# A change to a kernel

A Trainium2 kernel in raw Bass. Each change is traced through the code before it is run; then its result is given, and at the end why.

## The inputs

From the reference program:

~~~python
D_MODEL = 2048
BATCH = 1
SEQ = 512
DEPTH = 1
PLE_DIM = 256
D_FF = 4 * D_MODEL
MIX_WIDTH = D_MODEL
HG_WIDTH = MIX_WIDTH // 2
HG_HEAD_DIM = 128
HG_HEADS = HG_WIDTH // HG_HEAD_DIM
GLA_WIDTH = MIX_WIDTH - HG_WIDTH
GLA_HEADS = 4
GLA_DV = GLA_WIDTH // GLA_HEADS
GLA_DK = GLA_DV // 2
GLA_KEY_WIDTH = GLA_HEADS * GLA_DK
GLA_GATE_RANK = 16
GLA_GATE_NORM = 16.0
CONV_WIDTH = 4
CHUNK = 64
EPS = 1e-6
SPLIT_POINTS = (
    HG_WIDTH,
    2 * HG_WIDTH,
    3 * HG_WIDTH,
    4 * HG_WIDTH,
    4 * HG_WIDTH + GLA_KEY_WIDTH,
    4 * HG_WIDTH + 2 * GLA_KEY_WIDTH,
    4 * HG_WIDTH + 2 * GLA_KEY_WIDTH + GLA_WIDTH,
    4 * HG_WIDTH + 2 * GLA_KEY_WIDTH + 2 * GLA_WIDTH,
)
IN_WIDTH = 4 * HG_WIDTH + 2 * GLA_KEY_WIDTH + 2 * GLA_WIDTH + GLA_GATE_RANK
CONV_CH = 2 * GLA_KEY_WIDTH + GLA_WIDTH
kernel_name = "hgrn2_gla_parallel_hybrid"
_drawn_inputs = setup_inputs
def setup_inputs(seed: int = 0) -> dict:
    key = jax.random.key(seed)
    ks = jax.random.split(key, 24)
    f32 = jnp.float32
    def nrm(k, shape, scale):
        return jax.random.normal(k, shape, f32) * scale
    def gain(k, shape):
        return 1.0 + 0.02 * jax.random.normal(k, shape, f32)
    return {
        "x": nrm(ks[0], (BATCH, SEQ, D_MODEL), 1.0),
        "p": nrm(ks[1], (DEPTH, BATCH, SEQ, PLE_DIM), 1.0),
        "g_mix": gain(ks[2], (DEPTH, D_MODEL)),
        "w_in": nrm(ks[3], (DEPTH, D_MODEL, IN_WIDTH), D_MODEL ** -0.5),
        "lb_logits": nrm(ks[4], (DEPTH, HG_WIDTH), 1.0),
        "g_hg_norm": gain(ks[5], (DEPTH, HG_WIDTH)),
        "conv_w": nrm(ks[6], (DEPTH, CONV_WIDTH, CONV_CH), CONV_WIDTH ** -0.5),
        "w_gla_gate": nrm(ks[7], (DEPTH, GLA_GATE_RANK, GLA_KEY_WIDTH), GLA_GATE_RANK ** -0.5),
        "b_gla_gate": nrm(ks[8], (DEPTH, GLA_KEY_WIDTH), 0.1),
        "g_gla_norm": gain(ks[9], (DEPTH, GLA_WIDTH)),
        "w_out": nrm(ks[10], (DEPTH, MIX_WIDTH, D_MODEL), MIX_WIDTH ** -0.5),
        "g_mlp": gain(ks[11], (DEPTH, D_MODEL)),
        "w_up": nrm(ks[12], (DEPTH, D_MODEL, D_FF), D_MODEL ** -0.5),
        "w_down": nrm(ks[13], (DEPTH, D_FF, D_MODEL), D_FF ** -0.5),
        "g_ple": gain(ks[14], (DEPTH, D_MODEL)),
        "w_pg": nrm(ks[15], (DEPTH, D_MODEL, D_MODEL), D_MODEL ** -0.5),
        "w_pp": nrm(ks[16], (DEPTH, PLE_DIM, D_MODEL), PLE_DIM ** -0.5),
        "g_final": gain(ks[17], (D_MODEL,)),
    }
def setup_inputs(seed=0):
    import zlib
    import numpy as np
    out = dict(_drawn_inputs(seed))
    spreads = {}
    factors = {'g_mix': 2.698,
     'g_hg_norm': 88.39,
     'w_gla_gate': 4.88,
     'b_gla_gate': 41.476,
     'g_gla_norm': 93.001,
     'g_mlp': 11.916,
     'g_ple': 200.0,
     'g_final': 22.337,
     'p': 8.0,
     'w_pg': 8.0,
     'w_pp': 8.0}
    for name, (base, spread) in spreads.items():
        noise = np.random.default_rng([zlib.crc32(name.encode()), seed]).standard_normal(out[name].shape)
        drawn = base * np.exp(spread * noise) if base else spread * noise
        out[name] = __import__('jax').numpy.asarray(drawn.astype(out[name].dtype))
    for name, factor in factors.items():
        out[name] = (out[name] * factor).astype(out[name].dtype)
    return out
~~~

## The kernel

This version passes the check below. Parts that the changes do not touch are left out, as marked.

~~~python
import math
from contextlib import ExitStack
import concourse.bass as bass
from concourse import mybir
F32 = mybir.dt.float32
F32R = mybir.dt.float32r
BF16 = mybir.dt.bfloat16
U8 = mybir.dt.uint8
ALU = mybir.AluOpType
ACT = mybir.ActivationFunctionType
ds = bass.ds
P = 128
S = 512
NT = S // P
D = 2048
KT = D // P
HG_HEADS, GLA_HEADS = 8, 4
HEADS = HG_HEADS + GLA_HEADS
HG_W = HG_HEADS * P
GLA_KW = GLA_HEADS * P
GLA_W = GLA_HEADS * 2 * P
RANK = 16
IN_W = 4 * HG_W + 2 * GLA_KW + 2 * GLA_W + RANK
# ... lines 24 to 26 left out
GATE_NORM = 16.0
CONV = 4
LEVELS = 7
EXP_MAX = 85.0
# ... lines 31 to 36 stand in the diff
COL_GV = COL_GK + GLA_KW
COL_GR = COL_GV + GLA_W
COL_CODE = IN_W - P
HG_UNITS, GLA_UNITS = 4, 6
U_HG = 0
U_CODE = U_HG + HG_UNITS * HG_HEADS
U_GLA = U_CODE + 1
U_OUT = U_GLA + GLA_UNITS * GLA_HEADS
# ... lines 45 to 71 left out
class Head:
    def __init__(self, kind, h):
        self.gla = kind == "gla"
        self.h = h
        self.H = HG_HEADS + h if self.gla else h
        self.vt = 2 if self.gla else 1
        self.units = GLA_UNITS if self.gla else HG_UNITS
        self.late = 5 if self.gla else 4
    def before(self, per_hg, per_gla):
        return per_hg * HG_HEADS + per_gla * self.h if self.gla else per_hg * self.h
    def sigmoid(self, what, j=0):
        if self.gla:
            return 2 * HG_HEADS + GLA_UNITS * self.h + (4 if what == "gate" else 0) + j
        return 2 * self.h + (1 if what == "gate" else 0)
    def operands(self):
        return self.sigmoid("conv", 1) if self.gla else self.sigmoid("key")
    def unit(self, j):
        return Unit(U_GLA + j, GLA_UNITS, self.h) if self.gla else Unit(U_HG + j, HG_UNITS, self.h)
class Unit:
    def __init__(self, first, per=0, i=0):
        self.first, self.per, self.i = first, per, i
        self.u = first + per * i
        self.slot = first % 2
        self.turn = first // 2 + per // 2 * i
    def next(self):
        return Unit(self.first + 1, self.per, self.i)
def build(nc, x, p, g_mix, w_in, lb_logits, g_hg_norm, conv_w, w_gla_gate, b_gla_gate, g_gla_norm,
# ... lines 99 to 111 left out
    with ctx:
# ... lines 113 to 119 left out
        u_hi = sb("u_hi", [P, KT, S], F32R)
        u_lo = sb("u_lo", [P, KT, S], F32R)
        w_raw = sb("w_raw", [P, 2, D])
        w_hi = sb("w_hi", [P, 2, D], F32R)
        w_lo = sb("w_lo", [P, 2, D], F32R)
        ident = sb("ident", [P, P])
        ones = sb("ones", [P, P])
# ... lines 127 to 133 left out
        ln_scale_col = sb("ln_scale_col", [P, 1])
# ... lines 135 to 143 left out
        w_gate = y[:, KT - 3, :]
# ... lines 145 to 148 left out
        zq = mx("zq", [P, S])
# ... lines 150 to 167 left out
        x_rs_diag = norm[:, 2, :]
# ... lines 169 to 200 left out
        bank = [ctx.enter_context(nc.psum_tensor(f"bank{i}", [P, S], F32)) for i in range(8)]
        rows_landed, gate_landed, p_landed = sem("rows_landed"), sem("gate_landed"), sem("p_landed")
# ... lines 203 to 212 left out
        pool_step, vec_ps, vec_ready, lb_step, lb_exp = (
            sem("pool_step"), sem("vec_ps"), sem("vec_ready"), sem("lb_step"), sem("lb_exp"))
        w_hi_ready, w_lo_ready = sem("w_hi_ready"), sem("w_lo_ready")
        z_done, z_evac = sem("z_done"), sem("z_evac")
        u_hi_ready, u_lo_ready = sem("u_hi_ready"), sem("u_lo_ready")
# ... lines 218 to 221 left out
        diag_ready, last_squared = sem("diag_ready"), sem("last_squared")
        stat_ps, stat_step, stat_act = sem("stat_ps"), sem("stat_step"), sem("stat_act")
        decay_act, decay_step = sem("decay_act"), sem("decay_step")
        b_ready = sem("b_ready")
        sig_step, sig_act = sem("sig_step"), sem("sig_act")
# ... lines 227 to 257 left out
        def diag_blocks(lv=None):
# ... lines 259 to 264 left out
        def load_rows(engine, half):
# ... lines 266 to 271 left out
            for rows, at, n, src in groups[half::2]:
                engine.dma_start(rows[at:at + n, :], src).then_inc(rows_landed, 16)
# ... lines 274 to 322 left out
        def _(sp):
            def load_x(c):
                sp.dma_start(x_in[:, :, c * S:(c + 1) * S], x_tok[:, :, c * S:(c + 1) * S]).then_inc(x_landed[c], 16)
            def load(unit, src, k, at=0):
                if not isinstance(at, int):
                    sp.compute_val(at * 4)
                if not isinstance(unit.u, int) or unit.u >= 2:
                    sp.wait_ge(w_lo_ready, unit.u - 1)
                sp.dma_start(w_raw[:, unit.slot, :].rearrange("q (k m) -> q k m", k=k), src)\
                    .then_inc(raw_landed[unit.slot], 16)
            def load_hg(hd, j):
                col = (COL_F, COL_Q, COL_I, COL_G)[j] + hd.h * P
                load(hd.unit(j), w_in_k[:, :, ds(col, P)], KT, col)
            def load_square(first, w, i, j):
                col = (2 * i + j) * P
                load(Unit(first + j, 2, i), w[:, :, ds(col, P)], KT, col)
            first = Head("hg", 0)
# ... lines 340 to 356 stand in the diff
            load(Unit(U_CODE), w_in_k[:, :, COL_CODE:IN_W], KT)
            with sp.Fori(0, GLA_HEADS) as i:
                hd = Head("gla", i)
                for j, col in enumerate((COL_GK + i * P, COL_GQ + i * P, COL_GV + i * 2 * P, COL_GV + i * 2 * P + P,
# ... lines 361 to 370 left out
            with sp.Fori(2, KT // 2) as i:
# ... lines 372 to 396 left out
            sp.wait_ge(w_lo_ready, U_DOWN - 1)
            load_down(r21(0), 0, 1, 0, w21_landed)
            store_forms(UPS // 2 - 2)
            for j, rows in ((0, 4), (1, 8), (3, 4), (2, KT), (4, 8), (5, 12), (6, 12)):
                if rows == KT:
                    sp.wait_ge(z_done, U_DOWN)
                else:
                    sp.wait_ge(x_read, rows)
# ... lines 405 to 466 left out
        def _(pool):
            def split_lo(unit):
                pool.wait_ge(w_hi_ready, unit.u + 1)
                pool.wait_ge(w_lo_ready, unit.u)
                pool.tensor_tensor(w_lo[:, unit.slot, :], w_raw[:, unit.slot, :],
                                   w_hi[:, unit.slot, :].bitcast(F32), ALU.subtract).then_inc(w_lo_ready, 1)
            pool.memset(ident[:], 0.0).then_inc(pool_step, 1)
            pool.wait_ge(pool_step, 1)
            pool.affine_select(out=ident[:], in_=ident[:], compare_op=ALU.not_equal, fill=1.0, base=0,
                               pattern=[[-1, P]], channel_multiplier=1).then_inc(pool_step, 1)
            pool.memset(ones[:], 1.0).then_inc(pool_step, 1)
            pool.memset(one_col[:], 1.0).then_inc(pool_step, 1)
            pool.memset(A[:], 0.0).then_inc(pool_step, 1)
            pool.memset(ln_scale_col[:], 2.0 ** -LN_SHIFT).then_inc(pool_step, 1)
            pool.memset(ln_shift_col[:], -LN_SHIFT * math.log(2.0)).then_inc(pool_step, 1)
            pool.memset(scan_mask[:], 1.0).then_inc(pool_step, 1)
            pool.wait_ge(pool_step, 8)
            pool.memset(scan_mask[:, :].rearrange("q (t c) -> q t c", c=P)[:, :, 0:1], 0.0).then_inc(pool_step, 1)
            step = 9
            for lv in range(LEVELS + 1):
# ... lines 487 to 491 left out
                pool.wait_ge(pool_step, step)
                pool.memset(m, 1.0).then_inc(pool_step, 1)
                pool.wait_ge(pool_step, step + 1)
                if diagonal:
                    pool.affine_select(out=m, in_=m, compare_op=ALU.is_equal, fill=0.0, base=0,
                                       pattern=[[0, NT], [-1, P]], channel_multiplier=1).then_inc(pool_step, 1)
                    pool.wait_ge(pool_step, step + 2)
                    pool.tensor_copy(mask_diag[:], m).then_inc(pool_step, 1)
                    step += 3
                    continue
                pool.affine_select(out=m, in_=m, compare_op=ALU.is_ge, fill=0.0, base=0,
                                   pattern=[[0, NT], [-2 * half, n], [0, half]], channel_multiplier=1)\
                    .then_inc(pool_step, 1)
                pool.wait_ge(pool_step, step + 2)
                pool.affine_select(out=m, in_=m, compare_op=ALU.is_ge, fill=0.0, base=half - 1,
                                   pattern=[[0, NT], [2 * half, n], [0, half]], channel_multiplier=-1)\
                    .then_inc(pool_step, 1)
# ... lines 509 to 516 stand in the diff
            pool.wait_ge(xT_stored[KT // 4 - 2], 16)
            pool.memset(kl[:], 0.0).then_inc(pool_step, 1)
            assert step + 2 == POOL_STEPS
            pool.wait_ge(xT_ps, KT)
            pool.wait_ge(x_squared, NT * NT)
            pool.memset(w_gate, 0.0).then_inc(gate_zeroed, 1)
            def gate_weights(hd):
                pool.wait_ge(alpha_ps, hd.h)
                pool.tensor_copy(w_gate_h[:], w_gate[:, ds(hd.h * P, P)]).then_inc(alpha_w, 1)
            def differences(hd):
                for lv in range(LEVELS):
                    if hd.gla and lv == EARLY + 2:
                        split_lo(hd.unit(5))
# ... lines 530 to 533 left out
                    elif lv == 1:
# ... lines 535 to 539 left out
                    pool.tensor_tensor(tmp[:, lv % 2, :].rearrange("q (n c) -> q n c", c=2 << lv), bv, ref,
                                       ALU.subtract).then_inc(diff_ready, 1)
            def square_sum(hd):
                pool.wait_ge(osq_act, 2 * hd.h + 2)
                pool.tensor_tensor(norm[:, 0, :], norm[:, 0, :], norm[:, 1, :], ALU.add).then_inc(osq_ready, 1)
            first = Head("hg", 0)
# ... lines 546 to 552 stand in the diff
                gate_weights(Head("gla", i))
                square_sum(Head("gla", i - 1))
                differences(Head("gla", i))
            for k in range(POOL_Y):
                pool.wait_ge(u_hi_ready, KT + k + 1)
                pool.tensor_tensor(u_lo[:, k, :], y[:, k, :], u_hi[:, k, :].bitcast(F32), ALU.subtract)\
                    .then_inc(u_lo_ready, 1)
            pool.wait_ge(y_ready, HEADS)
            pool.memset(sum_sq[:], 0.0).then_inc(sum_done, 1)
            with pool.Fori(0, KT) as i:
                pool.wait_ge(z_evac, R_OUT + 1 + i)
# ... lines 564 to 576 left out
        def _(act):
            load_rows(act, 1)
            act.preload_act_table_set("natural_log_exp_and_others")
            def split_hi(unit, done):
                if not isinstance(done, int) or done > 0:
                    act.wait_ge(z_done, done)
                act.wait_ge(raw_landed[unit.slot], 16 * unit.turn + 16)
                act.activation(w_hi[:, unit.slot, :], w_raw[:, unit.slot, :], ACT.Copy).then_inc(w_hi_ready, 1)
            def rms_ln_exp(buf, step, count, done, n):
                act.wait_ge(step, count)
# ... lines 587 to 595 left out
            def inverse_1_plus_exp(n, scale, src=None):
                act.activation(ez[:], ez[:] if src is None else src, ACT.Exp, scale=scale).then_inc(sig_act, 1)
# ... lines 598 to 602 left out
            def forget_gate(hd):
                n = hd.before(5, 3)
                act.wait_ge(sig_step, SIG_V * hd.sigmoid("key") + 1)
                act.activation(tmp[:, 2, :], tmp[:, 0, :], ACT.Exp, scale=-1.0).then_inc(decay_act, 1)
                inverse_1_plus_exp(hd.sigmoid("key"), 1.0, tmp[:, 0, :])
                soft_part(n + 1)
                act.activation(tmp[:, 2, :], tmp[:, 2, :], ACT.Ln, bias=one_col[:, :],
                               scale=lb[:, ds(hd.h, 1)]).then_inc(decay_act, 1)
# ... lines 611 to 657 left out
            def iteration(hd, prev):
                def slot(j):
                    split_hi(hd.unit(j + 1), hd.unit(j).u)
                if prev:
                    slot(0)
                    place_cross(prev)
                    place_values(prev)
                    output_gates(prev)
# ... lines 666 to 677 stand in the diff
                    silu(hd, "conv", 1)
                    slot(3)
                level_exps(hd, range(EARLY + 1))
                if hd.gla:
                    silu(hd, "conv", 2)
                slot(hd.late - 1)
                if hd.gla:
                    silu(hd, "conv", 3)
                level_exps(hd, range(EARLY + 1, LEVELS))
                cross_exps(hd)
                if hd.gla:
                    slot(5)
            act.wait_ge(vec_ready, 1)
            for k in range(KT):
# ... lines 692 to 698 stand in the diff
                    act.activation(lb_e[:], lb_e[:], ACT.Exp).then_inc(lb_exp, 1)
                c, t = k // NT, k % NT
                act.wait_ge(x_landed[c], 16)
                if k:
                    act.wait_ge(x_squared, k)
                act.activation(x_square, x_in[:, t, c * S:(c + 1) * S], ACT.Square,
                               accum_out=x_sum[:, k:k + 1]).then_inc(x_squared, 1)
                if k == 0:
# ... lines 707 to 712 stand in the diff
            split_hi(Unit(U_CODE + 1), U_CODE)
            iteration(Head("gla", 0), Head("hg", HG_HEADS - 1))
            with act.Fori(1, GLA_HEADS) as i:
                iteration(Head("gla", i), Head("gla", i - 1))
            last = Head("gla", GLA_HEADS - 1)
            def split_y(tiles):
                for k in tiles:
                    act.activation(u_hi[:, k, :], y[:, k, :], ACT.Copy).then_inc(u_hi_ready, 1)
# ... lines 721 to 736 left out
            act.wait_ge(z_done, U_OUT)
# ... lines 738 to 746 left out
            for k in range(KT):
                if k < KT - 1:
                    act.wait_ge(u_read, (KT - 1) * (GLA_HEADS + KT // 2 - 2) + k + 1)
                if k == 0:
                    act.wait_ge(z_evac, R_MLP - 1)
                if k == KT - 1:
                    act.wait_ge(z_evac, R_MLP)
# ... lines 754 to 767 left out
            def square_up(i):
                act.wait_ge(z_evac, U_MLP + i + 1)
# ... lines 770 to 775 left out
            def down_hi(G, l):
                s, j, i = HUS * G + l, l // 2, l % 2
                if s < 4:
                    act.wait_ge(z_done, U_DOWN - 1 + s // 2)
# ... lines 780 to 940 left out
            act.activation(h[:, 0:KT // 2, t * P:(t + 1) * P], h[:, 0:KT // 2, t * P:(t + 1) * P], ACT.Copy,
                           scale=tok[:, 1, t:t + 1]).then_inc(tok_scaled_act, 1)
        @block.vector
# ... lines 944 to 949 stand in the diff
                v.wait_ge(z_done, unit.u + 1)
                v.tensor_tensor(dst, bank[unit.slot][:, :], rs_u[:], ALU.mult).then_inc(z_evac, 1)
            def mean_square(buf, ps, n, step):
                v.tensor_scalar(buf[0], ps, 1.0 / n, EPS, ALU.mult, ALU.add).then_inc(step, 1)
            def refine(buf, out_, step, n, done, count):
                v.wait_ge(done, count)
                v.tensor_tensor(buf[2], buf[1], buf[1], ALU.mult).then_inc(step, 1)
                v.wait_ge(step, n + 1)
                v.tensor_tensor(buf[2], buf[2], buf[0], ALU.mult).then_inc(step, 1)
                v.wait_ge(step, n + 2)
                v.tensor_scalar(buf[2], buf[2], -0.5, 1.5, ALU.mult, ALU.add).then_inc(step, 1)
                v.wait_ge(step, n + 3)
                v.tensor_tensor(out_, buf[1], buf[2], ALU.mult).then_inc(step, 1)
            norm_bufs = [norm[:, i, :] for i in range(3)]
            norm2_bufs = [norm2[:, i, :] for i in range(3)]
            def stream_mean(n, bufs):
                v.wait_ge(stat_ps, n + 1)
# ... lines 967 to 969 left out
            def refine_inverse(n):
# ... lines 971 to 974 left out
                v.scalar_tensor_tensor(out=inverse, in0=ez[:], scalar=2.0, in1=inverse, op0=ALU.subtract,
# ... lines 976 to 979 left out
                v.wait_ge(sig_step, SIG_V * n)
                v.tensor_scalar(ez[:], z, -EXP_MAX, None, ALU.max).then_inc(sig_step, 1)
            def apply_silu(hd, what, j, z, scale=1.0):
# ... lines 983 to 993 stand in the diff
                    .then_inc(sig_step, 1)
                v.wait_ge(decay_act, hd.before(5, 3) + 5)
                v.scalar_tensor_tensor(out=zf[:], in0=zf[:], scalar=0.0, in1=tmp[:, 1, :],
                                       op0=ALU.min, op1=ALU.subtract).then_inc(decay_step, 1)
                v.wait_ge(decay_step, 2 * hd.h + 1)
                v.tensor_tensor(zf[:], zf[:], tmp[:, 2, :], ALU.add).then_inc(decay_step, 1)
                v.wait_ge(decay_step, 2 * hd.h + 2)
                v.tensor_tensor_scan(b[:], scan_mask[:], zf[:], 0.0, ALU.mult, ALU.add).then_inc(b_ready, 1)
# ... lines 1002 to 1005 left out
            def alpha_out(hd):
                v.wait_ge(decay_act, hd.before(5, 3) + 3)
                v.scalar_tensor_tensor(out=zf[:], in0=zf[:], scalar=0.0, in1=tmp[:, 1, :],
                                       op0=ALU.min, op1=ALU.subtract).then_inc(decay_step, 1)
# ... lines 1010 to 1013 left out
            def conv(hd, i, dst, ct):
                n = (4 * hd.h + i) * 4
                tap = lambda j: vec1[:, ds(ct + V_CONV + 16 * j, 1)]
                v.wait_ge(z_evac, hd.unit((0, 1, 2, 3)[i]).u + 1)
# ... lines 1018 to 1053 left out
            def place_levels(hd, levels):
                for lv in levels:
# ... lines 1056 to 1060 left out
                    v.wait_ge(pool_step, POOL_STEPS)
# ... lines 1062 to 1071 left out
            def place_early(hd):
                diag, used = counted(hd.H + 1), counted(hd.H)
                v.wait_ge(pool_step, POOL_STEPS)
# ... lines 1075 to 1079 left out
            def output_gate(hd):
                for j in range(hd.vt):
                    v.wait_ge(z_evac, hd.unit((4 if hd.gla else 3) + j).u + 1)
# ... lines 1083 to 1087 left out
            def head_output(hd):
# ... lines 1089 to 1091 left out
                for j in range(hd.vt):
# ... lines 1093 to 1100 left out
                    v.tensor_tensor(tile(y, hd.h * 2 + (HG_HEADS + j) if hd.gla else hd.h), norm[:, 2, :],
                                    zg[:, j, :], ALU.mult).then_inc(done, 1)
            def iteration(hd, prev):
                def slot(j):
                    if hd.gla and j == 4:
                        return
                    if hd.gla and j == 5:
                        v.wait_ge(w_lo_ready, hd.unit(5).u + 1)
                    split_lo(hd.unit(j + 1))
                if prev:
                    slot(0)
# ... lines 1112 to 1135 stand in the diff
                if prev:
                    head_output(prev)
                if hd.gla:
                    apply_silu(hd, "conv", 1, zq[:], float(P) ** -0.5)
                    evacuate(hd.unit(2), conv_in[:, CONV - 1:])
                    slot(3)
                v.wait_ge(sig_step, SIG_V * (hd.operands() + 1))
                if not hd.gla:
                    v.wait_ge(z_evac, hd.unit(1).u + 1)
                if prev is None:
                    v.wait_ge(pool_step, POOL_STEPS)
                level_products(hd, range(EARLY + 1))
                if hd.gla:
                    conv(hd, 2, zv[:, 0, :], hd.h * 2 + 8)
                    apply_silu(hd, "conv", 2, zv[:, 0, :])
                    evacuate(hd.unit(3), conv_in[:, CONV - 1:])
                else:
                    evacuate(hd.unit(2), zv[:, 0, :])
                slot(hd.late - 1)
# ... lines 1155 to 1164 left out
                if hd.gla:
                    slot(5)
                    evacuate(hd.unit(5), zg[:, 1, :])
                else:
                    evacuate(hd.unit(3), zg[:, 0, :])
            v.wait_ge(vec_ps, 1)
            v.tensor_copy(vec1[:], bank[1][:, 0:P])
            v.tensor_copy(vec2[:], bank[1][:, P:P + N_VEC2]).then_inc(vec_ready, 1)
            logit = vec2[:, W_LB:W_LB + HG_HEADS]
            for k in range(KT):
                v.wait_ge(xT_ps, k + 1)
                v.tensor_copy(h[:, k, :], bank[2 + k % 6][:, :]).then_inc(xT_copied, 1)
                if k >= 1:
                    split_x = k - 1
                    v.wait_ge(u_hi_ready, split_x + 1)
                    v.scalar_tensor_tensor(out=u_lo[:, split_x, :], in0=h[:, split_x, :],
                                           scalar=vec1[:, V_MIX + split_x:V_MIX + split_x + 1],
                                           in1=u_hi[:, split_x, :].bitcast(F32), op0=ALU.mult,
                                           op1=ALU.subtract).then_inc(u_lo_ready, 1)
                if k == 1:
                    v.wait_ge(vec_ready, 1)
# ... lines 1186 to 1191 stand in the diff
                    v.wait_ge(lb_step, 2)
                    v.tensor_tensor(lb_e[:], lb_e[:], lb_r[:], ALU.mult).then_inc(lb_step, 1)
                    v.wait_ge(lb_step, 3)
                    v.tensor_tensor(lb[:], lb_e[:], lb_e[:], ALU.subtract).then_inc(lb_step, 1)
# ... lines 1196 to 1199 left out
            v.scalar_tensor_tensor(out=u_lo[:, k, :], in0=h[:, k, :], scalar=vec1[:, V_MIX + k:V_MIX + k + 1],
                                   in1=u_hi[:, k, :].bitcast(F32), op0=ALU.mult, op1=ALU.subtract)\
                .then_inc(u_lo_ready, 1)
# ... lines 1203 to 1205 left out
                v.tensor_tensor(x_sum[:, 0:width], x_sum[:, 0:width], x_sum[:, width:2 * width], ALU.add)\
                    .then_inc(x_stat_step, 1)
            v.wait_ge(x_stat_step, 2)
            x_rs_bufs = [x_rs[:, i, :] for i in range(3)]
# ... lines 1210 to 1222 stand in the diff
            with v.Fori(1, GLA_HEADS) as i:
                iteration(Head("gla", i), Head("gla", i - 1))
            last = Head("gla", GLA_HEADS - 1)
            place_levels(last, range(EARLY, LEVELS))
            def split_y(tiles):
                for k in tiles:
                    v.wait_ge(u_hi_ready, KT + k + 1)
                    v.tensor_tensor(u_lo[:, k, :], y[:, k, :], u_hi[:, k, :].bitcast(F32), ALU.subtract)\
# ... lines 1231 to 1233 left out
            split_lo(Unit(U_OUT + 1))
# ... lines 1235 to 1237 left out
            def add_to_h(r, bk, m):
                v.wait_ge(z_done, r + 1)
                v.tensor_tensor(tile(h, m), tile(h, m), bank[bk][:, :], ALU.add).then_inc(z_evac, 1)
# ... lines 1241 to 1254 left out
            def split_h(k, at, n):
                v.wait_ge(u_hi_ready, KT * n + k + 1)
                v.scalar_tensor_tensor(out=u_lo[:, k, :], in0=h[:, k, :], scalar=vec1[:, at + k:at + k + 1],
                                       in1=u_hi[:, k, :].bitcast(F32), op0=ALU.mult, op1=ALU.subtract)\
                    .then_inc(u_lo_ready, 1)
# ... lines 1260 to 1263 left out
            def relu_up(i):
                unit = Unit(U_MLP + i)
                v.wait_ge(z_done, unit.u + 1)
                if i >= 2:
                    v.wait_ge(a_ready, i - 1)
                v.scalar_tensor_tensor(out=relu[:, i % 2, :], in0=bank[unit.slot][:, :], scalar=0.0,
                                       in1=rs_u[:], op0=ALU.max, op1=ALU.mult).then_inc(z_evac, 1)
            def forms_sum(p):
# ... lines 1272 to 1275 left out
                v.tensor_tensor(s1, a22, a21, ALU.subtract).then_inc(sum_step, 1)
# ... lines 1277 to 1283 left out
            def forms_lo(p):
# ... lines 1285 to 1291 left out
                v.tensor_tensor(stage[:, FORM_SUMS:, 1, :], sums[:, :, :], stage[:, FORM_SUMS:, 0, :].bitcast(F32),
                                ALU.subtract).then_inc(form_lo, 1)
# ... lines 1294 to 1300 left out
            def sum_t1(G, i):
                if G:
                    v.wait_ge(half_lo, HUS * G - 1 + i)
                else:
                    v.wait_ge(w_lo_ready, U_DOWN)
# ... lines 1306 to 1320 left out
            def add_products(u):
# ... lines 1322 to 1325 left out
                rows, cols = ((0, 0), (0, 0), (1, 0), (1, 1), (1, 1), (1, 0), (0, 1))[j]
# ... lines 1327 to 1353 left out
            def turn_lo(n):
                v.wait_ge(xg_hi, n + 1)
                k = turn_tile(n)
                v.scalar_tensor_tensor(out=xg(n, 1), in0=bank[2 + n % 2][:, :], scalar=vec1[:, V_PLE + k:V_PLE + k + 1],
                                       in1=xg(n, 0).bitcast(F32), op0=ALU.mult, op1=ALU.subtract).then_inc(xg_lo, 1)
# ... lines 1359 to 1380 left out
            def gate_lo(r, pos):
# ... lines 1382 to 1388 left out
                v.tensor_tensor(lo_half(s), src, hi_half(s).bitcast(F32), ALU.subtract).then_inc(half_lo, 1)
# ... lines 1390 to 1400 left out
            def gate_add(q, t):
                n = NT * q + t
                e, inv = gate_e[:, t, :], gate_inv[:, t % 2, :]
                step = gate_added(q, t) - 4
# ... lines 1405 to 1437 left out
            def row_sum(first, n, step, at):
                sums_of = x_sum[:, :].rearrange("q (a t) -> q a t", t=NT)[:, :, first:first + n]
                for i, width in enumerate((2, 1)):
                    if i:
                        v.wait_ge(step, at + i)
                    v.tensor_tensor(sums_of[:, 0:width, :], sums_of[:, 0:width, :], sums_of[:, width:2 * width, :], ALU.add)\
                        .then_inc(step, 1)
                v.wait_ge(step, at + 2)
# ... lines 1446 to 1448 left out
            for r, (q, tiles) in enumerate(ROUNDS):
                for pos in range(GATE_HUS):
# ... lines 1451 to 1479 left out
                    if r == LAST and pos == 6:
                        v.wait_ge(gained, 14)
                        rows = h[:, :, 0:P]
                        v.tensor_scalar(rows, rows, tok[:, 1, 0:1], None, ALU.mult).then_inc(tok_scaled, 1)
# ... lines 1484 to 1493 left out
            rows = h[:, :, 2 * P:3 * P]
            v.tensor_scalar(rows, rows, tok[:, 1, 2:3], None, ALU.mult).then_inc(tok_scaled, 1)
            rows = h[:, KT // 2:KT, 3 * P:S]
            v.tensor_scalar(rows, rows, tok[:, 1, 3:4], None, ALU.mult).then_inc(tok_scaled, 1)
        @block.tensor
        def _(pe):
            def tri(ps, whi, wlo, xhi, xlo, start, stop, shared=False):
                pe.matmul(ps, whi, xhi, start=start, stop=False, skip_group_check=shared)
                pe.matmul(ps, whi, xlo, start=False, stop=False, skip_group_check=shared)
                return pe.matmul(ps, wlo, xhi, start=False, stop=stop, skip_group_check=shared)
            def wtiles(unit, k, m=0, cols=P):
                at = k * cols + m * P
                return w_hi[:, unit.slot, at:at + P], w_lo[:, unit.slot, at:at + P]
            def product(unit, r, bk, between=(), rows=range(KT), read=None):
                pe.wait_ge(w_lo_ready, unit.u + 1)
                if not isinstance(r, int) or r >= 2:
                    pe.wait_ge(z_evac, r - 1)
                for k in rows:
                    if k in between:
                        between[k]()
                    last = tri(bank[bk][:, :], *wtiles(unit, k), u_hi[:, k, :], u_lo[:, k, :], k == 0, k == KT - 1)
                    if read is not None and k < KT - 1:
                        last.then_inc(read, 1)
                if rows[-1] == KT - 1:
                    last.then_inc(z_done, 1)
            def early_scores(hd):
                pe.wait_ge(sig_step, SIG_V * (hd.operands() + 1))
                if not hd.gla:
                    pe.wait_ge(z_evac, hd.unit(1).u + 1)
                pe.wait_ge(y_ready, hd.H)
                for t in range(NT):
                    last = pe.matmul(bank[2][:, t * P:(t + 1) * P], row(kk, t), row(zq, t), start=True, stop=True)
                last.then_inc(diag_done, 1)
                for lv in range(EARLY):
                    level_scores(hd, lv)
# ... lines 1529 to 1535 left out
            def late_scores(hd):
                pe.wait_ge(level_placed, LEVELS * hd.H + EARLY)
                for lv in range(EARLY, LEVELS):
                    level_scores(hd, lv)
                pe.wait_ge(cross_ready, hd.H + 1)
                pe.wait_ge(cross_placed, hd.H)
                kd, qd = tmp[:, 2, :], tmp[:, 0, :]
                pe.matmul(bank[6][:, 2 * P:3 * P], row(kd, 0), row(qd, 0), start=True, stop=True)
                pe.matmul(bank[6][:, 3 * P:4 * P], row(kd, 2), row(qd, 3), start=True, stop=True)
                pe.matmul(bank[7][:, 0:2 * P], row(kd, 3), qd[:, P:3 * P], start=True, stop=True)
                pe.matmul(bank[7][:, 2 * P:4 * P], row(kd, 1), qd[:, P:3 * P], start=True, stop=True)\
                    .then_inc(cross_done, 1)
            def values(hd):
                if hd.gla:
                    pe.wait_ge(sig_step, SIG_V * (hd.sigmoid("conv", 3) + 1))
                else:
                    pe.wait_ge(z_evac, hd.unit(2).u + 1)
                for v in range(hd.vt):
                    for t in range(NT):
                        last = pe.transpose(bank[2 + v][:, t * P:(t + 1) * P], zv[:, v, t * P:(t + 1) * P], ident[:, :])
                last.then_inc(vT_done, 1)
            def outputs(hd):
                pe.wait_ge(level_placed, LEVELS * (hd.H + 1))
                pe.wait_ge(cross_placed, hd.H + 1)
                pe.wait_ge(v_placed, hd.H + 1)
                for v in range(hd.vt):
                    for t in range(NT):
                        last = pe.matmul(bank[2 + 2 * v][:, t * P:S], V[:, t, v * P:(v + 1) * P],
                                         A[:, t * S:3 * P * t + S], start=(t == 0), stop=(t == NT - 1))
                last.then_inc(o_done, 1)
            def square_sums(hd):
                if isinstance(hd.h, int) and hd.H == HEADS - 1:
                    pe.wait_ge(osq_act, 2 * GLA_HEADS)
                    pe.matmul(bank[3][:, :], ones[:, :], norm[:, 0, :], start=True, stop=False)
                    pe.matmul(bank[3][:, :], ones[:, :], norm[:, 1, :], start=False, stop=True).then_inc(norm_ps, 1)
                    return
                if hd.gla:
                    pe.wait_ge(osq_ready, hd.h + 1)
                else:
                    pe.wait_ge(osq_ready_hg, hd.h + 1)
                pe.matmul(bank[3][:, :], ones[:, :], norm[:, 0, :], start=True, stop=True).then_inc(norm_ps, 1)
            def alpha(hd):
                pe.wait_ge(alpha_w, hd.h + 1)
                pe.wait_ge(z_evac, U_CODE + 1)
                pe.wait_ge(level_placed, LEVELS * hd.H)
                pe.matmul(bank[5][:, :], w_gate_h[:, :], code, start=True, stop=True).then_inc(alpha_ps, 1)
# ... lines 1582 to 1601 stand in the diff
                        early_scores(hd)
                late_scores(hd)
            pe.wait_ge(rows_landed, 16 * 9)
            pe.wait_ge(pool_step, 2)
            pe.transpose(bank[1][:, 0:P], rows1, ident[:, :])
            pe.transpose(bank[1][:, P:P + N_VEC2], rows2[0:N_VEC2, :], ident[0:N_VEC2, 0:N_VEC2]).then_inc(vec_ps, 1)
            def x_tile(k):
                pe.wait_ge(x_landed[k // 4], 16)
                if k >= 6:
                    pe.wait_ge(xT_copied, k - 5)
                for t in range(NT):
# ... lines 1613 to 1631 stand in the diff
            last = Head("gla", GLA_HEADS - 1)
            def y_tile(k):
                def run():
                    if k == 1:
                        values(last)
                    if k == 4:
                        outputs(last)
                    if k == 12:
                        square_sums(last)
                    if k < POOL_Y:
                        pe.wait_ge(u_lo_ready, KT + k + 1)
                    else:
                        pe.wait_ge(y_lo_ready, k - POOL_Y + 1)
                return run
            others, own = range(KT - 2), range(KT - 2, KT)
            first, second = (Unit(U_OUT), U_OUT, U_OUT % 2), (Unit(U_OUT + 1), U_OUT + 1, (U_OUT + 1) % 2)
            product(*first, {k: y_tile(k) for k in others}, others)
            product(*second, (), others)
# ... lines 1650 to 1655 left out
            def h_tile(k):
                def run():
                    if k == 10:
                        stream_sum(1)
                    pe.wait_ge(u_lo_ready, KT + POOL_Y + k + 1)
                return run
            def turn_h(k):
                def run():
                    if k >= 2:
                        pe.wait_ge(h_placed, k - 1)
                    for t in range(NT):
                        last = pe.transpose(bank[3 + k % 2][:, t * P:(t + 1) * P], h[:, k, t * P:(t + 1) * P], ident[:, :])
                    last.then_inc(h_turned, 1)
                return run
            for i in range(UPS):
                unit = Unit(U_MLP + i)
                between = ()
                if i == 0:
                    between = {k: h_tile(k) for k in range(KT)}
                elif 4 <= i < 4 + KT:
                    between = {KT // 2: turn_h(i - 4)}
# ... lines 1677 to 1720 left out
            def gate_half(r, pos, between=()):
# ... lines 1722 to 1737 left out
                for t in tiles:
                    bk = bank[4 * (q % 2 if pos == 4 else (q + 1) % 2) + t][:, :]
                    for k in range(2):
                        rows = slice(t * P, (t + 1) * P)
# ... lines 1742 to 1754 left out
            for r in range(LAST + 1):
                for pos in range(GATE_HUS):
                    between = ()
                    if r == 0 and pos == 1:
                        pe.wait_ge(added, GATES - 2)
                        between = turns(8)
                    elif r == 0 and pos == 2:
                        pe.wait_ge(added, GATES)
                        between = turns(12)
                    elif r == 0 and pos == 3:
                        pe.wait_ge(p_landed, 16)
                        between = {0: lambda: turn_p(0), 1: lambda: turn_p(1)}
# ... lines 1767 to 1783 left out
~~~

## The check

Each version is built for the chip and then run in the instruction-level simulator with its race detector on. The run must end, and the outputs must be finite and agree with the reference within bounds. A version can fail by a data race, a semaphore race, a deadlock, NaN or inf, wrong values, a read of memory that it has not written, or a refusal by the build. The simulator fills memory that was never written with NaN and refuses most reads of bytes that still belong to an earlier tile. The race detector takes semaphore waits and drains, with what follows from them, as order. Queue order serves between TensorE's matmuls and transposes, except in the row-tile case below; on another engine it does not order a compute instruction's write after an earlier compute instruction's read, whatever the distance. It also counts as data races, when nothing orders them, two engines on one PSUM bank and 32-partition quadrant, reads included; two matmuls from different row tiles of one tiling mode into one bank and quadrant; and two Pool instructions in which different Q7 cores both read or both write the same 16 partitions, the cores being counted from each operand's start partition. A wait on an engine's compute instruction covers its earlier compute instructions. Most reads of SBUF or PSUM bytes last written under another tensor's name are refused, padding included.

## Change 1, to the kernel above

~~~diff
--- before.py
+++ after.py
@@ -31,6 +31,8 @@
 LN_SHIFT = 62
 LN_MAX = 41.0
 EARLY = 3
+LAG = 6
+SPLIT = 6
 COL_Q, COL_F, COL_I, COL_G = 0, HG_W, 2 * HG_W, 3 * HG_W
 COL_GQ = 4 * HG_W
 COL_GK = COL_GQ + GLA_KW
@@ -340,17 +342,19 @@
             load_rows(sp, 0)
             load_x(0)
             load_hg(first, 0)
-            for c in range(1, NT):
+            load_x(1)
+            load_hg(first, 1)
+            for c in range(2, NT):
                 load_x(c)
-            load_hg(first, 1)
+            load_hg(first, 2)
+            load_hg(first, 3)
             for c in range(KT // 4):
                 sp.wait_ge(xT_copied, 4 * c + 4)
                 sp.dma_start(xT_dram[4 * c:4 * c + 4].rearrange("k q s -> q k s"), h[:, 4 * c:4 * c + 4, :])\
                     .then_inc(xT_stored[c], 16)
             sp.wait_ge(gate_zeroed, 1)
-            sp.dma_start(w_gate[P - RANK:P, :], w_gla_gate[0]).then_inc(gate_landed, 16)
-            load_hg(first, 2)
-            load_hg(first, 3)
+            for rows in (P - RANK, P - 2 * RANK):
+                sp.dma_start(w_gate[rows:rows + RANK, :], w_gla_gate[0]).then_inc(gate_landed, 16)
             with sp.Fori(1, HG_HEADS) as i:
                 for j in range(HG_UNITS):
                     load_hg(Head("hg", i), j)
@@ -509,8 +513,6 @@
                 pool.wait_ge(pool_step, step + 3)
                 pool.tensor_copy(masks[:, lv, :], m).then_inc(pool_step, 1)
                 step += 4
-                if lv == 2:
-                    split_lo(Unit(1))
             pool.wait_ge(xT_stored[KT // 4 - 1], 16)
             pool.wait_ge(u_lo_ready, KT)
             pool.memset(conv_in[:, 0:CONV - 1], 0.0).then_inc(pool_step, 1)
@@ -546,7 +548,7 @@
             differences(first)
             with pool.Fori(1, HG_HEADS) as i:
                 differences(Head("hg", i))
-            pool.wait_ge(gate_landed, 16)
+            pool.wait_ge(gate_landed, 32)
             gate_weights(Head("gla", 0))
             differences(Head("gla", 0))
             with pool.Fori(1, GLA_HEADS) as i:
@@ -666,12 +668,15 @@
                 slot(1)
                 if prev:
                     square_o(prev)
+                else:
+                    slot(2)
                 if hd.gla:
                     alpha(hd)
                     silu(hd, "conv", 0)
                 else:
                     forget_gate(hd)
-                slot(2)
+                if prev:
+                    slot(2)
                 if prev:
                     head_norm(prev)
                 if hd.gla:
@@ -692,7 +697,7 @@
                 act.wait_ge(xT_copied, k + 1)
                 act.activation(u_hi[:, k, :], h[:, k, :], ACT.Identity,
                                scale=vec1[:, V_MIX + k:V_MIX + k + 1]).then_inc(u_hi_ready, 1)
-                if k == 10:
+                if k == 4:
                     split_hi(Unit(1), 0)
                 if k == 2:
                     act.wait_ge(lb_step, 1)
@@ -707,6 +712,7 @@
                     split_hi(Unit(0), 0)
             rms_ln_exp([x_rs[:, i, :] for i in range(3)], x_stat_step, 3, x_stat_act, 0)
             act.wait_ge(lb_step, 5)
+            act.wait_ge(pool_step, 9)
             iteration(Head("hg", 0), None)
             with act.Fori(1, HG_HEADS) as i:
                 iteration(Head("hg", i), Head("hg", i - 1))
@@ -944,6 +950,12 @@
         def _(v):
             def split_lo(unit):
                 v.wait_ge(w_hi_ready, unit.u + 1)
+                if isinstance(unit.u, int) and unit.u == U_CODE:
+                    hi = w_hi[:, unit.slot, :].rearrange("q (k c) -> q k c", c=P)
+                    raw = w_raw[:, unit.slot, :].rearrange("q (k c) -> q k c", c=P)
+                    v.tensor_tensor(hi[:, :, P - 2 * RANK:P - RANK], raw[:, :, P - RANK:P],
+                                    hi[:, :, P - RANK:P].bitcast(F32), ALU.subtract).then_inc(w_lo_ready, 1)
+                    return
                 v.tensor_tensor(w_lo[:, unit.slot, :], w_raw[:, unit.slot, :],
                                 w_hi[:, unit.slot, :].bitcast(F32), ALU.subtract).then_inc(w_lo_ready, 1)
             def evacuate(unit, dst):
@@ -983,11 +995,13 @@
                 refine_inverse(hd.sigmoid(what, j))
                 v.scalar_tensor_tensor(out=z, in0=z, scalar=-scale, in1=inverse, op0=ALU.mult, op1=ALU.mult)\
                     .then_inc(sig_step, 1)
-            def forget_gate(hd):
+            def forget_gate(hd, between=None):
                 v.wait_ge(z_evac, hd.unit(0).u + 1)
                 v.wait_ge(cross_done, hd.H)
                 v.wait_ge(sig_step, SIG_V * hd.sigmoid("key"))
                 v.tensor_scalar(tmp[:, 0, :], zf[:], -LN_MAX, EXP_MAX, ALU.max, ALU.min).then_inc(sig_step, 1)
+                if between:
+                    between()
                 n = hd.sigmoid("key")
                 refine_inverse(n)
                 v.tensor_scalar(kk[:], inverse, minus_one_plus_lb[:, ds(hd.h, 1)], None, ALU.mult)\
@@ -1112,24 +1126,31 @@
                     place_levels(prev, range(EARLY, LEVELS))
                     output_gate(prev)
                 if prev is None:
+                    slot(1)
                     v.wait_ge(stat_ps, 1)
                     v.tensor_copy(rs_u[:], bank[2][:, :]).then_inc(x_stat_step, 1)
                     v.wait_ge(x_stat_step, 8)
                     for c in range(KT // 4):
                         v.wait_ge(xT_stored[c], 16)
                 evacuate(hd.unit(0), conv_in[:, CONV - 1:] if hd.gla else zf[:])
-                slot(1)
+                if prev:
+                    slot(1)
                 if hd.gla:
                     alpha_in(hd)
                     conv(hd, 0, kk[:], hd.h + 4)
                     alpha_out(hd)
                     apply_silu(hd, "conv", 0, kk[:])
                     evacuate(hd.unit(1), conv_in[:, CONV - 1:])
-                else:
+                elif prev:
                     forget_gate(hd)
                     evacuate(hd.unit(1), zq[:])
-                slot(2)
+                else:
+                    def query():
+                        evacuate(hd.unit(1), zq[:])
+                        slot(2)
+                    forget_gate(hd, query)
                 if prev:
+                    slot(2)
                     head_mean(prev)
                 if hd.gla:
                     conv(hd, 1, zq[:], hd.h)
@@ -1186,6 +1207,8 @@
                     v.tensor_tensor(lb_e[:], logit, logit, ALU.subtract).then_inc(lb_step, 1)
                 if k == 1:
                     split_lo(Unit(0))
+                if k == 6:
+                    split_lo(Unit(1))
                 if k == 4:
                     v.wait_ge(lb_exp, 1)
                     v.reciprocal(lb_r[:], lb_e[:]).then_inc(lb_step, 1)
@@ -1210,13 +1233,14 @@
             mean_square(x_rs_bufs, x_sum[:, 0:NT], D, x_stat_step)
             refine(x_rs_bufs, x_rs_bufs[1], x_stat_step, 3, x_stat_act, 2)
             v.wait_ge(x_stat_step, 7)
-            v.wait_ge(pool_step, 2)
+            v.wait_ge(pool_step, 9)
             for t in range(NT):
                 v.tensor_scalar(row(x_rs_diag, t), ident[:], x_rs[:, 1, t:t + 1], None, ALU.mult)\
                     .then_inc(diag_ready, 1)
             iteration(Head("hg", 0), None)
-            with v.Fori(1, HG_HEADS) as i:
+            with v.Fori(1, HG_HEADS - 1) as i:
                 iteration(Head("hg", i), Head("hg", i - 1))
+            iteration(Head("hg", HG_HEADS - 1), Head("hg", HG_HEADS - 2))
             split_lo(Unit(U_CODE + 1))
             evacuate(Unit(U_CODE), code)
             iteration(Head("gla", 0), Head("hg", HG_HEADS - 1))
@@ -1582,20 +1606,38 @@
             def stream_sum(n):
                 pe.wait_ge(sum_done, (KT + 1) * n)
                 pe.matmul(bank[2][:, :], ones[:, :], sum_sq[:, :], start=True, stop=True).then_inc(stat_ps, 1)
-            def iteration(hd, prev, between=()):
-                if prev:
-                    between = {4: lambda: values(prev)}
-                product(hd.unit(0), hd.unit(0).u, hd.unit(0).slot, between)
-                if prev is None:
-                    pe.wait_ge(diag_ready, NT)
-                    pe.matmul(bank[2][:, :], ones[:, :], x_rs_diag, start=True, stop=True).then_inc(stat_ps, 1)
-                if prev:
-                    outputs(prev)
+            def first_iteration(hd):
+                def step(j, k):
+                    last = tri(bank[j][:, :], *wtiles(hd.unit(j), k), u_hi[:, k, :], u_lo[:, k, :], k == 0, k == KT - 1)
+                    if k == KT - 1:
+                        last.then_inc(z_done, 1)
+                pe.wait_ge(w_lo_ready, 1)
+                for k in range(KT):
+                    if k + 4 < KT:
+                        x_tile(k + 4)
+                    pe.wait_ge(u_lo_ready, k + 1)
+                    step(0, k)
+                    if k == LAG:
+                        pe.wait_ge(vec_ready, 1)
+                        pe.wait_ge(w_lo_ready, 2)
+                    if k >= LAG:
+                        step(1, k - LAG)
+                for k in range(KT - LAG, KT):
+                    step(1, k)
+                pe.wait_ge(diag_ready, NT)
+                pe.matmul(bank[2][:, :], ones[:, :], x_rs_diag, start=True, stop=True).then_inc(stat_ps, 1)
+                product(hd.unit(2), hd.unit(2).u, hd.unit(2).slot)
+                product(hd.unit(3), hd.unit(3).u, hd.unit(3).slot, rows=range(SPLIT))
+                early_scores(hd)
+                product(hd.unit(3), hd.unit(3).u, hd.unit(3).slot, rows=range(SPLIT, KT))
+                late_scores(hd)
+            def iteration(hd, prev):
+                product(hd.unit(0), hd.unit(0).u, hd.unit(0).slot, {4: lambda: values(prev)})
+                outputs(prev)
                 if hd.gla:
                     alpha(hd)
                 product(hd.unit(1), hd.unit(1).u, hd.unit(1).slot)
-                if prev:
-                    square_sums(prev)
+                square_sums(prev)
                 for j in range(2, hd.units):
                     product(hd.unit(j), hd.unit(j).u, hd.unit(j).slot, read=u_read if j == GLA_UNITS - 1 else None)
                     if j == hd.late - 2:
@@ -1613,19 +1655,19 @@
                     last = pe.transpose(bank[2 + k % 6][:, t * P:(t + 1) * P], x_in[:, t, k * P:(k + 1) * P],
                                         ident[:, :])
                 last.then_inc(xT_ps, 1)
-            def ahead_of(k):
-                def run():
-                    if k + 4 < KT:
-                        x_tile(k + 4)
-                    pe.wait_ge(u_lo_ready, k + 1)
-                return run
             for k in range(4):
                 x_tile(k)
             pe.wait_ge(pool_step, 3)
-            iteration(Head("hg", 0), None, {k: ahead_of(k) for k in range(KT)})
+            first_iteration(Head("hg", 0))
             with pe.Fori(1, HG_HEADS) as i:
                 iteration(Head("hg", i), Head("hg", i - 1))
-            product(Unit(U_CODE), U_CODE, U_CODE % 2)
+            pe.wait_ge(w_lo_ready, U_CODE + 1)
+            pe.wait_ge(z_evac, U_CODE - 1)
+            for k in range(KT):
+                both = wtiles(Unit(U_CODE), k)[0]
+                pe.matmul(bank[U_CODE % 2][:, :], both, u_hi[:, k, :], start=k == 0, stop=False)
+                last_t = pe.matmul(bank[U_CODE % 2][:, :], both, u_lo[:, k, :], start=False, stop=k == KT - 1)
+            last_t.then_inc(z_done, 1)
             iteration(Head("gla", 0), Head("hg", HG_HEADS - 1))
             with pe.Fori(1, GLA_HEADS) as i:
                 iteration(Head("gla", i), Head("gla", i - 1))
~~~

### Trace

1. Hunks in order.
 - Constants: `LAG = 6`, `SPLIT = 6`.
 - SP: units 1, 2, 3 load earlier (`w_raw`, `raw_landed`). Two gate DMAs go to `w_gate` rows 112 and 96 (`gate_landed`).
 - Pool: loses `split_lo(Unit(1))` and waits `gate_landed` 32.
 - ACT: head 0 does `slot(2)` before `forget_gate`; `split_hi(Unit(1), 0)` moves from k=10 to k=4; `pool_step` 9 is awaited.
 - DVE: special split of U_CODE into `w_hi`; `forget_gate(between)`; head 0 order; Unit 1 split at k=6; `pool_step` 9; head 7 peeled.
 - PE: `first_iteration` interleaves banks 0 and 1; unit 3 is split at 6 rows; the code product uses two matmuls per k.

2. SP start. Does an earlier weight load block the x loads or overwrite live raw data? `load` waits only for u >= 2. Unit 1 has no wait. Unit 2 waits `w_lo_ready` 1 and unit 3 waits 2, both after all four `load_x`. At value 1, DVE has read raw slot 0, after ACT read it through `w_hi_ready` 1; at value 2 the same holds for slot 1. So both slots are free. Unit 2 has turn 1, so ACT waits 32 on `raw_landed[0]`; the first DMA had fully landed before the second was issued. Closed.

3. Start-up cycle? SP now sits at `w_lo_ready` 2 before any xT store. DVE k=6 needs `xT_ps` 7 and `w_hi_ready` 2. PE emits tiles 0 to 3, then tile 4 at k=0, tile 5 at k=1 and tile 6 at k=2. Tile 6 needs `xT_copied` 1. PE k=2 comes after `u_lo_ready` 2, which DVE gives at its k=2. ACT at k=4 needs `xT_copied` 5 and `raw_landed[1]` 16; neither depends on an xT store. DVE's k=6 therefore completes, SP proceeds, and the stores wait only on `xT_copied`.

4. PE interleave, k=6: tile 10 waits `xT_copied` 5, then `u_lo_ready` 7 (DVE k=7, after its k=6 split), then `vec_ready` 1 and `w_lo_ready` 2. `step(1, 0)` starts bank 1, whose old contents DVE copied before `vec_ready`. At k=15, tile 19 is skipped, `step(0, 15)` gives `z_done` 1 and `step(1, 9)` runs. The tail runs 10 to 15 and gives `z_done` 2. Does the second `start` clear the first group's bits? The Trainium skill's PSUM page limits the clear to the bank containing the output, and these are banks 0 and 1. Closed.

5. The statistic goes to bank 2, last used by x tile 12. `u_lo_ready` 16 follows DVE's copies of all tiles. `diag_ready` comes from DVE before its `iteration`, so DVE's later waits do not hold it back.

6. Head 0 middle. ACT `slot(1)` waits `z_done` 1 and writes `w_hi` slot 0. DVE `slot(1)` waits `w_hi_ready` 3, writes `w_lo` slot 0 and gives `w_lo_ready` 3. PE's unit 0 reads precede `z_done` 1, so the write is ordered through ACT. DVE then waits `stat_ps`, which PE gives after unit 1 without needing unit 2. Unit 0 is evacuated, giving `z_evac` 1, and PE's unit 2 starts.
 ACT `slot(2)` waits `z_done` 2 and raw unit 3. DVE writes `tmp[:, 0, :]`, then `query` waits `z_done` 2, gives `z_evac` 2, waits `w_hi_ready` 4 and gives `w_lo_ready` 4. ACT had no need of `sig_step` before `slot(2)`, so there is no cycle. `sig_step` counts are unchanged, since `query` increments only `z_evac` and `w_lo_ready`.

7. Unit 3: six rows need `w_lo_ready` 4 and `z_evac` 2, both given inside `query`, ahead of the level products. `early_scores` then runs with bank 1's group open; its diagonal products use bank 2. The interior of `level_scores` is left out, but z products own banks 0 and 1. Rows 6 to 15 continue with `k == 0` false, so they accumulate; `z_done` rises once, at `rows[-1] == 15`. DVE evacuates unit 2 before unit 3, and unit 2 is complete before the early scores. Closed.

8. Lost ordering. Unit 2 used to load after `gate_zeroed`, so `raw_landed` carried all of Pool's set-up to ACT and DVE. Which accesses needed that? `one_col`, `ln_scale_col`, `ln_shift_col` and `scan_mask` are steps 4, 6, 7 and 8 to 9: ident 1 and 2, ones 3, `one_col` 4, A 5, the two columns 6 and 7, mask 8, its zeroed column 9. ACT and DVE both now wait 9. `rms_ln_exp` for x stands before ACT's wait, but it stood before any raw wait for unit 2 in the old order too, so its ordering is unchanged. Masks, `kl` and `A` are protected by `v.wait_ge(pool_step, POOL_STEPS)` before `level_products` and in the place functions.

9. Does the mask scratch `m` share bytes with a buffer that head 0 now writes early? Its definition is in left-out lines 487 to 491. Pool fills it before any `xT_stored` wait, while `h` holds x, so a place in `h` is unlikely. The printed lines cannot settle `tmp`, `ez` or `kk`. No collision is shown.
 The other orderings carried by `gate_zeroed` remain. DVE waits all `xT_stored` itself before `zf` and `zq`, and ACT's gate writes follow DVE's `sig_step`. `w_gate` itself is still zeroed after `xT_ps` 16 and all squares.

10. Code split. Does DVE reach the `isinstance` branch? Peeled head 7 calls `slot(3)`, so `unit(4)` has u = 4 + 4*7 = 32 = U_CODE, an int, slot 0. The loop covers heads 1 to 6, then 7 with prev 6, so none is missed. The branch reads raw and hi columns 112 to 127 and writes hi columns 96 to 111 of each 128-column block, after `w_hi_ready` 33. Input and output columns are disjoint; the operands are F32 and F32R in SBUF starting at partition 0, legal for VectorE. `w_lo_ready` still rises by one, to 33.

11. Code product. PE waits `w_lo_ready` 33 and `z_evac` 31. It reads `w_hi` slot 0 only; ACT's next write to that slot waits `z_done` past this product. Thirty-two matmuls: start at k=0, stop on the last u_lo matmul, one `z_done`. Are the values right? Rows 112 to 127 give w_hi(u_hi + u_lo) and rows 96 to 111 give w_lo(u_hi + u_lo). Both 16-row groups of `w_gate` carry the same gate weights and the other rows are zero, so `alpha` adds the two parts. The result adds only the small w_lo*u_lo term. Rows 0 to 95 are finite products times zero.

12. Gate DMAs: disjoint rows 112 to 127 and 96 to 111, both after `gate_zeroed`. Pool waits the full 32, the sum of both, before the copy to `w_gate_h`. No intermediate value is used. Closed.

13. Removed Pool split: it incremented only `w_lo_ready`, so the `POOL_STEPS` assertion holds. Unit 1's increment now comes from DVE at k=6, after unit 0's at k=1, so values stay in unit order. PE's remaining `iteration` calls all have a previous head, so dropping its `if prev` is harmless.

14. Weighing: no certain fault appears. The riskiest access is the early head 0 gate work, which no longer inherits Pool's completion; `pool_step` 9 on ACT and DVE covers its constants and the `POOL_STEPS` wait covers the masks. The residual risk is an unseen alias of the mask scratch, a data race if present. The forecast is a pass.

Verdict before the run: it passes the check (chance of passing: 77 in 100).

### Result

The version passed the check. It also gave the right result on a Trainium2 chip.

## Why change 1 passed

A near version failed with a data race:

~~~text
RaceCondition: Single-core race (core 0)
READ(ln_scale_col) without proper synchronization with prior op WRITE(ln_scale_col) which is Pool instruction #11, but this READ is only synchronized with Pool instructions through #8.
Prior Instruction I-807 :  PL Memset out=[dt.float32@ln_scale_col_set:[[1, 128], [1, 1]]] mode=Const constant=545259520  update:S[pool_step]++1
Current Instruction I-1200 : ACT Activation wait:S[sig_act]>=1 out=[dt.float32@y_set+7168:[[8192, 128], [1, 512]]] in=[dt.float32@ez_set:[[512, 128], [1, 512]], dt.float32@ln_scale_col_set:[[1, 128], [1, 1]], 0.0000000000000000002168404344971009, 0] func=ActivationFunctionType.Ln  update:S[sig_act]++1
~~~

From that version to this one:

~~~diff
--- before.py
+++ after.py
@@ -713,4 +713,5 @@
             rms_ln_exp([x_rs[:, i, :] for i in range(3)], x_stat_step, 3, x_stat_act, 0)
             act.wait_ge(lb_step, 5)
+            act.wait_ge(pool_step, 9)
             iteration(Head("hg", 0), None)
             with act.Fori(1, HG_HEADS) as i:
@@ -1233,5 +1234,5 @@
             refine(x_rs_bufs, x_rs_bufs[1], x_stat_step, 3, x_stat_act, 2)
             v.wait_ge(x_stat_step, 7)
-            v.wait_ge(pool_step, 2)
+            v.wait_ge(pool_step, 9)
             for t in range(NT):
                 v.tensor_scalar(row(x_rs_diag, t), ident[:], x_rs[:, 1, t:t + 1], None, ALU.mult)\
~~~

The riskiest place is head 0's first gate work on ACT. In the old kernel SP issued `load_hg(first, 2)` after `sp.wait_ge(gate_zeroed, 1)`, and Pool reaches `gate_zeroed` only after all its set-up. ACT's `slot(1)` waits for that load on `raw_landed[0]` before `forget_gate`, so the constant columns were ordered by that chain. The change loads unit 2 before `gate_zeroed`, and the chain is gone.

The near version shows the loss: the ACT `Ln` with scale 2^-62 reads `ln_scale_col`, Pool #11, while ordered only through Pool #8. The memset of `ln_scale_col` is the sixth `pool_step` increment. Number 8 is likely `ones`, the third, reached through PE's `pe.wait_ge(pool_step, 3)`.

`act.wait_ge(pool_step, 9)` now stands before head 0's `iteration`. DVE's raised wait, 9 instead of 2, precedes the `sig_step` on which ACT's `forget_gate` waits, so by the code either line alone orders this read (not run). Nine increments cover `one_col`, both columns and `scan_mask`.

The rule is from the check and the message: a read on another engine needs a wait that covers the write. The skill's overview agrees that engines run unsynchronised.

The trace in hindsight. The forecast was right. Step 8 decided it: it saw that `raw_landed` used to carry Pool's set-up to ACT and DVE, counted `ln_scale_col` as step 6, and closed the read with the wait for 9. The near version's message confirms exactly that lost order.



Step 7 leaves the inside of `level_scores` unseen, step 8 the operands of `rms_ln_exp`, and step 9 the place of the mask scratch `m`. The passing run settles for the checker that none of these races, the `m` doubt of steps 9 and 14 included.

To carry over. When a load is moved ahead of a semaphore wait, list which other engines' writes reached later readers only through that load's completion, and check that each such constant still has a wait, direct or through another engine's signal, that covers its own increment.
